# A change to a kernel

A Trainium2 kernel in raw Bass. Each change is traced through the code before it is run; then its result is given, and at the end why.

## The inputs

From the reference program:

~~~python
D_MODEL = 1024
BATCH = 1
SEQ = 512
DEPTH = 1
GRID_W = 64
CTX_LEN = 256
H_RET = 4
RET_DK = 128
RET_DV = 128
RET_W = H_RET * RET_DV
H_GDN = 4
GDN_DK = 128
GDN_DV = 128
GDN_W = H_GDN * GDN_DV
SHORT_CONV = 3
CHUNK = 128
ROPE_BASE = 10000.0
N_STATE = 2 * RET_W + 2 * GDN_W + 4 * H_GDN
N_QUERY = 2 * RET_W + 2 * GDN_W + 2 * D_MODEL
N_IN = N_STATE + N_QUERY
N_EXPERTS = 64
TOP_K = 8
N_GROUPS = 8
TOPK_GROUPS = 4
D_EXPERT = 256
D_SHARED = 256
ROUTED_SCALE = 2.5
EXPERT_BLOCK = 128
EPS = 1e-6
D_MIX = D_MODEL
CONV_CH = D_MIX // 2
CONV_WIDTH = 31
N_HEADS = 8
HEAD_DIM = (D_MIX - CONV_CH) // N_HEADS
ATTN_W = N_HEADS * HEAD_DIM
NA_ROWS = 8
NA_COLS = 16
QB_W = 16
KB_W = 32
N_EXPERTS_2 = 16
D_EXPERT_2 = 2048
EC_FACTOR = 2
N_MOD = 6
NEG_INF = -1e30
W_IN_COLS = 2 * CONV_CH + 3 * ATTN_W
_drawn_inputs = setup_inputs
def setup_inputs(seed=0):
    out = dict(first_inputs(seed))
    for name, value in second_inputs(seed + 1).items():
        if name != "x":
            out[name + "_2"] = value
    return out
def setup_inputs(seed=0):
    import zlib
    import numpy as np
    out = dict(_drawn_inputs(seed))
    spreads = {}
    factors = {'norm_mix_post': 3.65,
     'norm_ffn_post': 5.486,
     'ret_gn_w': 4.362,
     'gdn_norm_w': 4.1,
     'ctx_2': 3.268,
     'b_mod_2': 4.5,
     'norm_mix_g_2': 8.0,
     'conv_b_2': 8.0,
     'conv_ln_g_2': 8.0,
     'conv_ln_b_2': 8.0,
     'rpb_2': 8.0,
     'norm_ffn_g_2': 8.0}
    for name, (base, spread) in spreads.items():
        noise = np.random.default_rng([zlib.crc32(name.encode()), seed]).standard_normal(out[name].shape)
        drawn = base * np.exp(spread * noise) if base else spread * noise
        out[name] = jnp.asarray(drawn.astype(out[name].dtype))
    for name, factor in factors.items():
        out[name] = (out[name] * factor).astype(out[name].dtype)
    return out
~~~

## The kernel

This version passes the check below. Parts that the changes do not touch are left out, as marked.

~~~python
from contextlib import ExitStack
import concourse.bass as bass
import numpy as np
from concourse import mybir
ALU = mybir.AluOpType
ACT = mybir.ActivationFunctionType
F32 = mybir.dt.float32
I32 = mybir.dt.int32
U32 = mybir.dt.uint32
AX = mybir.AxisListType.X
EPS = 1e-6
NX, NC = 4, 2
# ... lines 13 to 26 left out
        same = (r64 // (2 * s)) == (c64 // (2 * s))
# ... lines 28 to 51 left out
    cols, at = {}, 0
# ... lines 53 to 55 left out
    return np.concatenate([np.asarray(v, np.float32) for v in t.values()], 1), cols
# ... lines 57 to 61 left out
def band_tables():
    band, row, column = [], [], []
# ... lines 64 to 71 left out
    rows = [grouped(g, 2) for g in range(7)]
    return np.stack([64 * r + c for r, c in rows], 1).astype(np.int32)
CONSTS, CCOLS = mask_tables()
NCONST = CONSTS.shape[1]
class Signal:
    def __init__(self, sem, unit):
        self.sem, self.unit, self.n, self.table, self.total = sem, unit, 0, {}, None
    def up(self, *step):
        self.n += self.unit
        assert self.total is None or self.n <= self.table[step], (step, self.n)
        if self.total is None:
            self.table[step] = self.n
        return self.sem, self.unit
    def at(self, *step):
        return self.sem, self.table[step] if self.total is not None else 0
    def now(self):
        return self.sem, self.n
# ... lines 89 to 105 left out
class Area:
    def __init__(self, arena, lo, hi):
        self.arena, self.at, self.hi = arena, lo, hi
    def __call__(self, n):
        a = self.at
        self.at += n
        assert self.at <= self.hi, (self.at, self.hi)
        return self.arena[:, a:a + n]
def per_row(ap, n, m):
    return ap.rearrange("p (n o) -> p n o", o=1).broadcast_to([128, n, m])
def per_col(ap, n):
    return ap.rearrange("p (o m) -> p o m", o=1).broadcast_to([128, n, ap.shape[1]])
def heads(ap):
    return ap.rearrange("p (h n) -> p h n", h=4)
def hs(h):
    return slice(h * 128, (h + 1) * 128)
class Kernel:
    W = 53100
    def __init__(self, nc, ctx, I, out):
        self.nc, self.I, self.out = nc, I, out
        self.S = Signals(nc, ctx)
        self.arena = ctx.enter_context(nc.sbuf_tensor("arena", [128, self.W], F32))
        self.ps = [ctx.enter_context(nc.psum_tensor(f"b{i}", [128, 512], F32)) for i in range(8)]
        cst = Area(self.arena, 0, self.W)
        self.CT = cst(NCONST)
        self.C = {k: self.CT[:, a:a + n] for k, (a, n) in CCOLS.items()}
        self.ident = self.C["ident"]
        self.C["iota64"] = self.C["iota"][:, 0:64]
        self.X0 = cst.at
        self.X = cst(4096).rearrange("p (t d) -> p t d", t=4)
        self.R0 = cst.at
        self.G1, self.A2, self.S2, self.G2 = cst(1024), cst(1024), cst(1024), cst(1024)
        self.msb = cst(1536).rearrange("p (b n) -> p b n", b=3)
# ... lines 139 to 143 left out
        self.eps = self.tiny(1)
# ... lines 145 to 155 left out
    def tiny(self, n):
        self.small_at += n
        assert self.small_at <= 1024
        return self.small[:, self.small_at - n:self.small_at]
class Norm:
    def __init__(self, K, name, tiles, bufs, trash, ssc, dstT, banks, shared=True):
        self.shared = shared
        self.K, self.name, self.tiles, self.bufs, self.trash = K, name, tiles, bufs, trash
        self.ssc, self.dstT, self.banks = ssc, dstT, banks
        S = K.S
        self.mm, self.dve, self.act, self.pool = S("norm_mm"), S("norm_dve"), S("norm_act"), S("norm_pool")
    def bank(self, i, half):
        return self.K.ps[self.banks[(2 * i + half) % len(self.banks)]]
    def square(self, e, i):
        n, r = self.name, self.ssc[:, i:i + 1]
        e.wait_ge(*self.act.now())
        e.activation(self.trash, self.tiles[i][0], ACT.Square, accum_out=r).then_inc(*self.act.up(n, "sq", i))
        e.wait_ge(*self.act.at(n, "sq", i))
        e.activation(r, r, ACT.Sqrt, bias=self.K.eps, scale=1.0 / 1024).then_inc(*self.act.up(n, "rms", i))
    def scale(self, e, i):
        n, nb, r = self.name, len(self.bufs), self.ssc[:, i:i + 1]
        src, A, _, _ = self.tiles[i]
        e.wait_ge(*self.act.at(n, "rms", i))
        e.reciprocal(r, r).then_inc(*self.dve.up(n, "rms", i))
        e.wait_ge(*self.dve.at(n, "rms", i))
        if i >= nb:
            e.wait_ge(*self.mm.at(n, i - nb, 1))
        e.scalar_tensor_tensor(out=self.bufs[i % nb], in0=src, scalar=r, in1=A, op0=ALU.mult, op1=ALU.mult).then_inc(*self.dve.up(n, "scaled", i))
# ... lines 184 to 186 left out
        e.tensor_tensor(b, b, self.tiles[i][2], ALU.add).then_inc(*(self.pool if self.shared else self.dve).up(n, "row", i))
    def row(self, e, i):
        e.wait_ge(*(self.pool if self.shared else self.dve).at(self.name, "row", i))
    def transpose(self, e, i):
        n, nb, N = self.name, len(self.bufs), len(self.banks)
        self.row(e, i)
        for half in range(2):
            before = 2 * i + half - N
            if before >= 0:
                e.wait_ge(*(self.dve if self.shared and before % 2 else self.act).at(n, *self.last(before % 2), before // 2))
            for q in range(4):
                x = e.transpose(self.bank(i, half)[:, hs(q)], self.bufs[i % nb][:, hs(half * 4 + q)], self.K.ident)
            x.then_inc(*self.mm.up(n, i, half))
    def last(self, half):
        return ("out",) if self.shared or half else ("first",)
    def out_act(self, e, i):
        n, col = self.name, self.tiles[i][3]
        for half in range(1 if self.shared else 2):
            e.wait_ge(*self.mm.at(n, i, half))
            e.activation(self.dstT[:, half * 4:half * 4 + 4, col:col + 128], heads(self.bank(i, half)[:, :]),
                         ACT.Copy).then_inc(*self.act.up(n, *self.last(half), i))
    def out_dve(self, e, i):
        n, col = self.name, self.tiles[i][3]
        e.wait_ge(*self.mm.at(n, i, 1))
        e.tensor_copy(self.dstT[:, 4:8, col:col + 128], heads(self.bank(i, 1)[:, :])).then_inc(*self.dve.up(n, "out", i))
# ... lines 212 to 232 left out
    def out(self, e, i):
        e.wait_ge(*self.act.at(self.name, "out", i))
        if self.shared:
            e.wait_ge(*self.dve.at(self.name, "out", i))
    def done(self, e):
        self.out(e, len(self.tiles) - 1)
class Rows:
    def __init__(self, K, name, rows, gains, banks):
        self.K, self.name, self.rows, self.gains, self.banks = K, name, rows, gains, banks
        S = K.S
        self.mm, self.dve, self.act = S("rows_mm"), S("rows_dve"), S("rows_act")
    def spread(self, e, n):
        N = len(self.banks)
        _, j, sel, _, _ = self.rows[n]
# ... lines 247 to 256 left out
        dst, _, _, gain, _ = self.rows[n]
# ... lines 258 to 262 left out
    def take_dve(self, e, n):
        dst, _, _, gain, plus = self.rows[n]
        if gain is not None:
            for h in range(2):
                cs = slice(h * 512, (h + 1) * 512)
# ... lines 268 to 271 left out
    def done(self, e):
        for n, row in enumerate(self.rows):
            last = all((r[3] is None) != (row[3] is None) for r in self.rows[n + 1:])
            if last:
                e.wait_ge(*(self.act if row[3] is None else self.dve).at(self.name, n, 1))
def first_rows(K):
    S, C, I, ps, msb, HT = K.S, K.C, K.I, K.ps, K.msb, K.HT
    rows_at = K.area(K.R0, K.R0 + 4096)
    hb, trash = [rows_at(1024) for _ in range(3)], rows_at(1024)
    low, high = K.area(K.keep1, K.keep1 + 17716), K.area(K.keep1 + 27708)
# ... lines 282 to 287 left out
    mm, dve, act_ = S("first_mm"), S("first_dve"), S("first_act")
    tiles = [K.X[:, i, :] for i in range(4)] + [cx[:, i, :] for i in range(2)]
    K.first = dve
    x_rows = I["x"].rearrange("(t p) d -> p t d", p=128)
    pairs = lambda ap: ap.rearrange("p (n o) -> p n o", o=2)
    def bank(i, half):
        return ps[2 + (2 * i + half) % 6]
# ... lines 295 to 326 left out
    def out_act(e, i):
        e.wait_ge(*mm.at("T", i, 0))
        e.activation(HT[:, 0:4, i * 128:i * 128 + 128], heads(bank(i, 0)[:, :]), ACT.Copy).then_inc(*act_.up("out", i))
    def out_dve(e, i):
        e.wait_ge(*mm.at("T", i, 1))
        e.tensor_copy(HT[:, 4:8, i * 128:i * 128 + 128], heads(bank(i, 1)[:, :])).then_inc(*dve.up("out", i))
# ... lines 333 to 348 left out
            e.tensor_copy(msb[r, 0, :], ps[0][r, :]).then_inc(*dve.up("row", g))
# ... lines 350 to 393 left out
def projections(K):
    S, C, I, ps, HT = K.S, K.C, K.I, K.ps, K.HT
    ar = K.area(K.keep1)
    K.FM = FM = ar(12 * 772).rearrange("p (b n) -> p b n", b=12)
    K.RK = RK = ar(3072).rearrange("p (t n) -> p t n", t=6)
    K.RV = RV = ar(3072).rearrange("p (t n) -> p t n", t=6)
    K.RQ = RQ = ar(2048).rearrange("p (t n) -> p t n", t=4)
    GABf = ar(96)
    K.GAB = GABf.rearrange("p (t n) -> p t n", t=6)
    K.keep2 = ar.at
# ... lines 404 to 410 left out
    K.lg, K.alog, K.dtb = lgs[:, 0:8], lgs[:, 8:16], lgs[:, 16:24]
    came_w = [S.dma("win0"), S.dma("win1")]
    came_ab, came_cw, came_lg = S.dma("wab"), S.dma("convw"), S.dma("decays")
    mm, dve, act_, pool_ = S("proj_mm"), S("proj_dve"), S("proj_act"), S("proj_pool")
    K.proj_act, K.proj_dve, K.proj_pool, K.came_lg = act_, dve, pool_, came_lg
    SC = 128.0 ** -0.5
    groups = []
# ... lines 418 to 425 left out
    for ci, (kind, M, tiles) in enumerate((("rk", RK, 6), ("rv", RV, 6)), 4):
        groups += [(kind, ci, M[:, t, :], t, "A") for t in range(tiles)]
    of = lambda ci: [i for i, g in enumerate(groups) if g[1] == ci]
# ... lines 429 to 440 left out
        for i, (kind, ci, dst, where, _) in enumerate(groups):
# ... lines 442 to 471 left out
    def take_act(e, i):
        e.wait_ge(*mm.at(i))
        e.activation(groups[i][2], ps[i % 8][:, 0:width(i)], ACT.Copy,
                     scale=SC if groups[i][0] == "rk" else 1.0).then_inc(*act_.up("out", i))
# ... lines 476 to 518 left out
    K.wrq, K.came_wrq = wr[0], came_w[0]
    K.rope_k = Rope(K, "k", RK)
    K.rope_q = Rope(K, "q", RQ)
    return pe, dve_, act, pool, sp
class Rope:
    def __init__(self, K, name, M):
        C, S = K.C, K.S
# ... lines 526 to 537 left out
        e.tensor_tensor(self.t1, u[2], u[1], ALU.subtract).then_inc(*v.up(n, "first"))
        e.tensor_tensor(self.t2, self.t2, u[0], ALU.add).then_inc(*v.up(n, "done"))
# ... lines 540 to 544 left out
class ModRows:
    def __init__(self, K, mring, mres):
        S, I = K.S, K.I
        self.K, self.mring = K, mring
# ... lines 549 to 554 left out
        self.mm, self.dve = S("modrow_mm"), S("modrow_dve")
# ... lines 556 to 564 left out
        _, bm, _, b, dst = self.blocks[j]
# ... lines 566 to 576 left out
        _, _, _, b, dst = self.blocks[j]
# ... lines 578 to 597 left out
def by_heads(K):
    S, FM, ps = K.S, K.FM, K.ps
    ar = K.area(K.keep2)
    ar(128), ar(36)
    K.KT = KT = ar(3072).rearrange("p (h n) -> p h n", h=4)
    K.QT = QT = ar(2048).rearrange("p (h n) -> p h n", h=4)
    K.KM = KM = ar(3072).rearrange("p (t n) -> p t n", t=6)
    K.VM = VM = ar(3072).rearrange("p (t n) -> p t n", t=6)
    K.keep3 = ar.at
# ... lines 607 to 609 left out
    SC = 128.0 ** -0.5
    mm, dve, act_, pool_ = S("heads_mm"), S("heads_dve"), S("heads_act"), S("heads_pool")
    K.heads_mm, K.heads_dve, K.heads_act, K.heads_pool = mm, dve, act_, pool_
    col = lambda t: 1 + 128 * t if t < 4 else 515 + 128 * (t - 4)
    groups = [("v", t) for t in range(6)] + [("k", t) for t in range(6)] + [("q", t) for t in range(4)]
# ... lines 615 to 692 left out
        for name, M, tiles, last in (("k", KM, 6, 11), ("q", GQ, 4, 15)):
# ... lines 694 to 709 left out
def retention(K):
    S, C, ps = K.S, K.C, K.ps
# ... lines 712 to 722 left out
    K.keep4 = ar.at
    ra = K.area(K.R0, K.R0 + 4096)
    K.RO = RO = ra(2048).rearrange("p (t n) -> p t n", t=4)
    K.GO = ra(2048).rearrange("p (t n) -> p t n", t=4)
# ... lines 727 to 729 left out
    K.LA = LA = K.tiny(48).rearrange("p (t n) -> p t n", t=6)
    K.BE = BE = K.tiny(48).rearrange("p (t n) -> p t n", t=6)
# ... lines 732 to 734 left out
    mm, dve, act_, pool_ = S("ret_mm"), S("ret_dve"), S("ret_act"), S("ret_pool")
    K.ret = (mm, dve, act_, pool_)
    orders = ((4, 5, 0, 1, 2, 3), (5, 4, 3, 2, 1, 0))
    T = [("kt", t) for t in range(6)] + [("qt", t) for t in range(4)]
    groups = T + [("scan", s, d) for s in range(5) for d in range(2)]
    groups += [("sc", 0), ("sc", 1), ("o", 0), ("sc", 2), ("o", 1), ("sc", 3), ("o", 2), ("o", 3)]
    bank = {g: ps[i % 7] for i, g in enumerate(groups)}
# ... lines 742 to 795 left out
        e.activation(CD, lg, ACT.Exp, scale=128.0).then_inc(*act_.up("cd"))
# ... lines 797 to 805 left out
        e.activation(w1, w1, ACT.Exp, scale=-1.0).then_inc(*act_.up("exp"))
# ... lines 807 to 815 left out
        e.tensor_tensor(DT, DT, per_col(C["up"], 4), ALU.mult).then_inc(*dve.up("dt", 0))
# ... lines 817 to 885 left out
def delta_rule(K):
    S, C, ps = K.S, K.C, K.ps
# ... lines 888 to 917 left out
    first = {}
# ... lines 919 to 985 left out
    def pe_small(e, n, u):
        s, d, t = units[n]
        B = sets[n % 3]
        X, XT, P, BT = B["XX"][:, 0:256], B["XX"][:, 256:512], B["A"][:, 0:256], B["BT"]
# ... lines 990 to 1017 left out
    def pe_large(e, n, u):
        s, d, t = units[n]
        B = sets[n % 3]
# ... lines 1021 to 1076 left out
    def act_small(e, n, kind, lv):
        s, d, t = units[n]
        B = sets[n % 3]
# ... lines 1080 to 1088 left out
    def act_large(e, n, ph):
        s, d, t = units[n]
        B = sets[n % 3]
# ... lines 1092 to 1125 left out
    def dve_small(e, n, ph):
        s, d, t = units[n]
        B = sets[n % 3]
        XX = B["XX"]
# ... lines 1130 to 1154 left out
    def dve_large(e, n, ph):
        s, d, t = units[n]
        B = sets[n % 3]
# ... lines 1158 to 1214 left out
    def pool_small(e, n, ph):
        s, d, t = units[n]
        B = sets[n % 3]
# ... lines 1218 to 1233 left out
    def pool_large(e, n, ph):
        s, d, t = units[n]
        B = sets[n % 3]
# ... lines 1237 to 1253 left out
def mixer_out(K):
    S, C, I, ps, HT, X = K.S, K.C, K.I, K.ps, K.HT, K.X
# ... lines 1256 to 1511 left out
    def dve_(e):
# ... lines 1513 to 1540 left out
        for t in range(4):
            for c in range(2):
                for kind, at in (("ro", 0), ("go", 1024)):
                    cs = slice(at + c * 512, at + (c + 1) * 512)
                    e.wait_ge(*mm.at(kind, t, c))
                    e.tensor_tensor(GT[:, t, cs], GT[:, t, cs], bank[kind, t, c][:, :], ALU.mult).then_inc(*dve.up(kind, t, c))
                cs = slice(c * 512, (c + 1) * 512)
# ... lines 1548 to 1604 left out
def experts(K):
    S, C, I, ps = K.S, K.C, K.I, K.ps
    H2T = K.H2T
# ... lines 1608 to 1616 left out
    wrt = ar(512).rearrange("p (k n) -> p k n", k=8)
# ... lines 1618 to 1630 left out
    GS, KP, KQ, V8, IX, IXf, RS = ar(32), ar(32), ar(32), ar(32), ar(32), ar(32), ar(4)
    NR, CAPB, D, G1, G2, H, Z = (ar(64) for _ in range(7))
# ... lines 1633 to 1637 left out
    E0, TB, GI, WS = (later(160) for _ in range(4))
# ... lines 1639 to 1926 left out
    def weights(e):
        e.tensor_tensor(tke(TMP), tke(OH), byk(SC_), ALU.mult).then_inc(*dve.up("picked"))
        e.wait_ge(*dve.now())
        e.tensor_reduce(WK, o3(TMP), AX, ALU.add).then_inc(*dve.up("w", 0))
        e.wait_ge(*dve.now())
        e.tensor_reduce(RS, WK.rearrange("p (t k) -> p t k", t=4), AX, ALU.add).then_inc(*dve.up("w", 1))
        e.wait_ge(*dve.now())
        e.reciprocal(RS, RS).then_inc(*dve.up("w", 2))
        e.wait_ge(*dve.now())
        e.tensor_scalar(RS, RS, 2.5, None, ALU.mult).then_inc(*dve.up("w", 3))
        e.wait_ge(*dve.now())
        e.tensor_tensor(WK.rearrange("p (t k) -> p t k", t=4), WK.rearrange("p (t k) -> p t k", t=4), per_row(RS, 4, 8),
                        ALU.mult).then_inc(*dve.up("w", 4))
# ... lines 1940 to 2170 left out
def combine(K):
    S, ps, X = K.S, K.ps, K.X
# ... lines 2173 to 2192 left out
    def act(e):
        begin(e)
        for t in range(4):
# ... lines 2196 to 2200 left out
            e.activation(r, r, ACT.Sqrt, bias=K.eps, scale=1.0 / 1024).then_inc(*act_.up("rms", t))
# ... lines 2202 to 2208 left out
    def square(e, t):
        e.wait_ge(*dve.at("x", t))
        norm_x.square(e, t)
    def total(e, t):
# ... lines 2213 to 2219 left out
        e.tensor_tensor(YB[t], YA[t], K.G2, ALU.mult).then_inc(*dve.up("gained", t))
    def residual(e, t):
        r = ss2[:, 16 + t:17 + t]
        e.wait_ge(*act_.at("rms", t))
        e.reciprocal(r, r).then_inc(*dve.up("rms", t))
        e.wait_ge(*dve.now())
        e.scalar_tensor_tensor(out=X[:, t, :], in0=YB[t], scalar=r, in1=X[:, t, :], op0=ALU.mult, op1=ALU.add).then_inc(*dve.up("x", t))
# ... lines 2227 to 2242 left out
def projections2(K):
# ... lines 2244 to 2259 left out
    none = K.arena[:, none_at:none_at + 256]
    whole = lambda h: K.arena[:, table_at[h]:table_at[h] + 768]
    def bias(h, v):
        a = table_at[h] + 256 * v
# ... lines 2264 to 2270 stand in the diff
    came_pairs, kept_v, K.came_vp = S.dma("convw"), S.dma("wrt"), S.dma("xg0")
    wr = [ar(4096), ar(4096), K.area(K.keep1 + 12504)(4096)]
    came_cw, K.came_ln, came_gain = S.dma("convw2"), S.dma("lnr"), S.dma("gains2")
# ... lines 2274 to 2277 left out
    K.rows_b2 = rows = Rows(K, "block2b", [(K.G1, 2, "selx", None, 0.0), (K.S2, 3, "selx", None, 0.0), (K.G2, 5, "selx", None, 0.0),
# ... lines 2279 to 2284 left out
    number = {g: i for i, g in enumerate(order)}
    by = lambda i: dve if groups[i][0] == "vc" else act_
    def sp(e):
        for ci in range(5):
            if ci == 2:
                norm.done(e)
# ... lines 2291 to 2294 left out
            if ci == 2:
                e.dma_start(cw, I["convw_2"]).then_inc(*came_cw.up())
                e.dma_start(lnc, I["lnc_2"]).then_inc(*K.came_ln.up())
# ... lines 2298 to 2302 left out
        for t in range(4):
            e.wait_ge(*act_.at("out", number["v", t]))
            e.dma_start(K.vd[t * 128:(t + 1) * 128, :], VT[:, t, :]).then_inc(*kept_v.up("values", t))
# ... lines 2306 to 2349 left out
    def out(e, i):
        kind, _, where = groups[i]
        p = ps[i % 8]
        if kind == "vc":
            return
        if (kind, where) in (("v", 2), ("v", 3)):
            for n in range(2 * where - 4, 2 * where - 2):
                rows.take_act(e, n)
        e.wait_ge(*mm.at(i))
        if kind == "sg":
            e.activation(VC[:, where, 15:527], p[:, :], ACT.Sigmoid).then_inc(*act_.up("out", i))
        elif kind == "q":
            e.activation(by_groups(QF[:, where, :]), by_rows(p[:, :]), ACT.Copy, scale=-0.125).then_inc(*act_.up("out", i))
        elif kind == "k":
            e.activation(by_groups(KF[:, where, :]), by_rows(p[:, :]), ACT.Copy).then_inc(*act_.up("out", i))
        else:
            e.activation(VT[:, where, :], p[:, :], ACT.Copy).then_inc(*act_.up("out", i))
# ... lines 2367 to 2415 left out
def attention(K):
# ... lines 2417 to 2426 left out
    low, z_ = K.tiny(32), K.tiny(32)
    m4, v4 = K.tiny(4), K.tiny(4)
# ... lines 2429 to 2496 left out
    def values(e, n):
# ... lines 2498 to 2518 left out
    def act(e):
# ... lines 2520 to 2543 left out
        for b in range(4):
            e.wait_ge(*mm.at("back", b))
            e.activation(YCT[:, b, :], ps[4 + (b + 1) % 4][:, :], ACT.Silu, bias=K.lnc[:, 4 + b:5 + b],
                         scale=K.lnc[:, b:b + 1]).then_inc(*act_.up("yc", b))
        ya(e, 3)
    def take(e, n):
        e.wait_ge(*mm.at("spread", n, 0))
        if n >= 2:
            e.wait_ge(*mm.at("values", n - 2))
        e.activation(PT[n % 2][:, 0, :, :], heads(ps[0][:, :]), ACT.Copy).then_inc(*act_.up("pt", n, 0))
    def ya(e, c):
        if c == 0:
            e.wait_ge(*act_.at("sq", 3))
        e.wait_ge(*mm.at("values", 4 * c + 3))
        e.activation(YAT[:, c, :].rearrange("p (r g c) -> p g r c", r=8, g=8),
                     ps[2 + c % 2][:, :].rearrange("p (g r c) -> p g r c", r=8, g=8), ACT.Copy).then_inc(*act_.up("ya", c))
    def dve_(e):
        for n in range(N + 1):
# ... lines 2562 to 2567 left out
            if n == 0:
                e.wait_ge(*act_.at("ym", 3))
                e.tensor_scalar(m4, m4, -1.0 / 512, None, ALU.mult).then_inc(*dve.up("mean"))
            if n == 7:
                e.wait_ge(*act_.at("std"))
                e.reciprocal(v4, v4).then_inc(*dve.up("rstd"))
            if 8 <= n < 12:
                t = n - 8
                e.wait_ge(*dve.at("rstd"))
                e.tensor_scalar(YM[:, t, :], YM[:, t, :], m4[:, t:t + 1], v4[:, t:t + 1], ALU.add, ALU.mult).then_inc(*dve.up("normed", t))
        for i in range(2):
            spread_out(e, N - 1, i)
    def lowest(e, n):
# ... lines 2581 to 2587 left out
        for i in range(2):
            h = 2 * c + i
            if b == 0:
                e.wait_ge(*proj_dve.at("table", h))
            e.tensor_tensor_reduce(out=halves(SB[n % 3][:, i, :]), in0=halves(score(n, i)[:, :]), in1=K.bias(h, KINDS[b]),
                                   scale=1.0, scalar=3.0e38, op0=ALU.add, op1=ALU.min,
                                   accum_out=low[:, 2 * n + i:2 * n + i + 1]).then_inc(*dve.up("low", n, i))
    def divided(e, n):
        z = z_[:, 2 * n:2 * n + 2]
        e.wait_ge(*act_.at("exp", n, 1))
        e.reciprocal(z, z).then_inc(*dve.up("z", n))
# ... lines 2599 to 2602 left out
    def spread_out(e, n, i):
        e.wait_ge(*mm.at("spread", n, i))
        if n >= 2:
            e.wait_ge(*mm.at("values", n - 2))
# ... lines 2607 to 2613 stand in the diff
    under = K.area(K.keep1 + 16504)
    K.H2Tf, K.H2a, K.wrt2 = under(4096), under(2048), under(128)
    K.after2 = under.at
# ... lines 2617 to 2625 stand in the diff
    groups = [("o", t, c) for t in range(4) for c in range(2)]
    def bank(g):
        return 5 + (2 * g[1] + g[2]) % 3
    def pe(e):
        for i, g in enumerate(groups):
# ... lines 2631 to 2636 left out
            if i == 0:
                e.wait_ge(*K.att[2].at("yc", 3))
            for k in range(4):
# ... lines 2640 to 2688 stand in the diff
    return pe, dve_, act, pool, nothing
def experts2(K):
    S, C, I, ps, X = K.S, K.C, K.I, K.ps, K.X
# ... lines 2692 to 2696 left out
    SIL = ar(1024).rearrange("p (c n) -> p c n", c=2)
# ... lines 2698 to 2702 left out
    XG, XSf = ar(1024), ar(1024)
    XS = XSf.rearrange("p (k n) -> p k n", k=8)
    msbf = K.msb.rearrange("p b n -> p (b n)")
# ... lines 2706 to 2723 stand in the diff
    came_xg = [S.dma("xs0"), S.dma("xs1")]
    sent = S.dma("out")
    mm, dve, act_, pool_ = S("ec_mm"), S("ec_dve"), S("ec_act"), S("ec_pool")
# ... lines 2727 to 2736 left out
    at = {u: i for i, u in enumerate(pieces)}
# ... lines 2738 to 2742 left out
    back_to.update({g: ps[free_banks[i % 7]] for i, g in enumerate(late)})
    reused = {g: late[i - 7] for i, g in enumerate(late) if i >= 7}
    def opened(e):
        all_of(e, *K.mix2)
        K.rows_b2.done(e)
    def rows_out(e):
        for t in range(4):
            e.wait_ge(*norm.pool.at("ffn2", "row", t))
            e.dma_start(K.h2d[t * 128:(t + 1) * 128, :], K.H2[t]).then_inc(*kept.up(t))
        e.dma_start(tokens, I["tokens_2"]).then_inc(*came_gf.up("tokens"))
        e.dma_start(gfin, I["gfin_2"]).then_inc(*came_gf.up("gfin"))
    def sp(e):
        all_of(e, *K.att)
        e.dma_start(K.wrt2, I["w_rt_2"].rearrange("p k n -> p (k n)")).then_inc(*K.came_wr2.up())
        for i, (kind, n, q, *part) in enumerate(pieces):
            if i == 4:
                opened(e)
            if i == 5:
                rows_out(e)
            if i == 7:
                e.wait_ge(*pool_.at("g2h", 1))
            if i == 8:
                e.wait_ge(*mm.at("route", 3))
# ... lines 2766 to 2768 left out
            if part:
                e.dma_start(slots[place][part[0]], weight[:, part[0] * 2048:part[0] * 2048 + 2048]).then_inc(*came[place].up("w", i))
            elif whole[place] is None:
# ... lines 2772 to 2778 stand in the diff
        for t in range(4):
            e.wait_ge(*dve.at("final", t))
            e.dma_start(K.out[0, t * 128:(t + 1) * 128, :], X[:, t, :]).then_inc(*sent.up(t))
        for s in S.by.values():
            if s.total:
                e.wait_ge(*s.end())
    def weights(e, u):
        i = at[u]
        e.wait_ge(*came[i % NR].at("w", i))
# ... lines 2788 to 2797 stand in the diff
            r = slice(64 * o, 64 * o + 64)
            e.matmul(ps[6][r, 0:16], IXf, K.ident[0:16, 0:16], start=True, stop=True, skip_group_check=True)
            e.matmul(ps[6][r, 16:32], TOPV, K.ident[0:16, 0:16], start=True, stop=True, skip_group_check=True)
            x = e.matmul(ps[6][r, 32:40], IXf, eye[:, o, :], start=True, stop=True, skip_group_check=True)
        x.then_inc(*mm.up("columns"))
        e.wait_ge(*dve.at("columns"))
# ... lines 2804 to 2831 left out
    def tokens_T(e, q):
        e.wait_ge(*came_xg[q % 2].at(q))
        for half in range(2):
# ... lines 2835 to 2838 left out
            x.then_inc(*mm.up("tokens", q, half))
    def gate_up(e, n, twos):
        q = n // 2
        e.wait_ge(*act_.at("tokens", q))
        e.wait_ge(*dve.at("tokens", q))
# ... lines 2844 to 2869 left out
    def back(e, n):
        e.wait_ge(*dve.at("st", n))
        e.wait_ge(*dve.at("y", n))
        for t in range(4):
            for hf in range(2):
# ... lines 2875 to 2882 left out
                elif n:
                    e.wait_ge(*dve.at("add", n - 1, 3, hf))
                    if n % 2 == 1:
                        e.wait_ge(*(dve if hf else act_).at("tokens", n // 2))
                else:
                    e.wait_ge(*(dve if hf else act_).at("tokens", 0))
                r = slice(64 * hf, 64 * hf + 64)
# ... lines 2890 to 2898 stand in the diff
                if n:
                    e.wait_ge(*dve.at("hid", n - 1, 1))
                e.wait_ge(*mm.at("piece", ("g", n, 3)))
                for c in range(2):
# ... lines 2903 to 2909 stand in the diff
            e.activation((XG, XSf)[t % 2], X[:, t, :], ACT.Square, accum_out=r).then_inc(*act_.up("sq", t))
            e.wait_ge(*act_.now())
            e.activation(r, r, ACT.Sqrt, bias=K.eps, scale=1.0 / 1024).then_inc(*act_.up("rms", t))
    def tokens_act(e, q):
        if q:
            e.wait_ge(*mm.at("piece", ("u", 2 * q - 1, 3)))
        e.wait_ge(*mm.at("tokens", q, 0))
        e.activation(XS[:, 0:4, :], heads(ps[6][:, :]), ACT.Copy).then_inc(*act_.up("tokens", q))
    def tokens_dve(e, q):
        if q:
            e.wait_ge(*mm.at("piece", ("u", 2 * q - 1, 3)))
        e.wait_ge(*mm.at("tokens", q, 1))
# ... lines 2922 to 2949 stand in the diff
        e.tensor_copy(W16, ps[6][:, 16:32]).then_inc(*dve.up("columns"))
        e.wait_ge(*came_gf.end())
        tokens_dve(e, 0)
        for n in range(17):
# ... lines 2954 to 2961 left out
            if n > 0:
                q = n - 1
                for t in range(4):
                    for hf in range(2):
                        o = X[:, t, hf * 512:(hf + 1) * 512]
# ... lines 2967 to 2976 left out
    def hidden(e, n):
# ... lines 2978 to 2980 left out
        for c in range(2):
            e.wait_ge(*act_.at("silu", n, c))
            e.tensor_tensor(HID[:, c, :], SIL[:, c, :], ps[2 + c][:, :], ALU.mult).then_inc(*dve.up("hid", n, c))
    def weighted(e, q):
        if q >= 2:
            e.wait_ge(*mm.at("back", q - 2, 3, 1))
        else:
            e.wait_ge(*pool_.at("g2h", 1))
        e.tensor_scalar(ST[q % 2], tokens, ID16[:, q:q + 1], W16[:, q:q + 1], ALU.is_equal, ALU.mult).then_inc(*dve.up("st", q))
        e.wait_ge(*mm.at("piece", [u for u in pieces if u[:2] == ("d", q)][-1]))
        e.tensor_tensor(Y2[q % 2], sums[q][:, :], G2h, ALU.mult).then_inc(*dve.up("y", q))
    def final(e, t):
        r = ss2[:, 12 + t:13 + t]
        e.wait_ge(*act_.at("rms", t))
        e.reciprocal(r, r).then_inc(*dve.up("rms", t))
        e.wait_ge(*dve.now())
# ... lines 2997 to 3008 stand in the diff
            if q:
                e.wait_ge(*mm.at("tokens", q - 1, 1))
            e.indirect_dma_start(XG, None, K.h2d, off(IDP.bitcast(U32)[:, q:q + 1])).then_inc(*came_xg[q % 2].up(q))
# ... lines 3012 to 3043 left out
def layouts(i):
    f = lambda k: np.asarray(i[k])
    A = {"consts": CONSTS}
# ... lines 3047 to 3079 left out
    A["w_in"] = A["w_in"].reshape(12, 128, 4096)
    A["w_rt"] = kp(f("w_router")[0])
    A["rbias"] = rows(f("router_bias")[0]).reshape(128, 64)
    def gu(g, u):
        g, u = (m.reshape(-1, 8, 128, 2, 128) for m in (g, u))
        return np.stack([g, u], 4).reshape(-1, 8, 128, 512).transpose(0, 2, 1, 3)
    A["w_gus"] = gu(f("w_sh_gate"), f("w_sh_up"))[0]
    A["w_gu"] = gu(f("w_gate")[0], f("w_up")[0])
    dn = lambda m: m.reshape(-1, 2, 128, 1024).transpose(0, 2, 1, 3)
# ... lines 3089 to 3094 left out
    A["gains_2"] = rows(f("norm_mix_g_2")[0], f("norm_ffn_g_2")[0], f("norm_final_g_2"))
    A["tokens_2"] = np.broadcast_to(np.arange(512, dtype=np.float32), (128, 512))
    A["gfin_2"] = rows(f("norm_final_g_2")).reshape(128, 1024)
    w = f("w_in_2")[0]
# ... lines 3099 to 3105 stand in the diff
    A["pairs_2"] = pair_rows()
    wo = kq(f("w_out_2")[0])
    A["w_out_2"] = np.stack([wo[:, :, :512], wo[:, :, 512:]])
    A["w_rt_2"] = kp(f("w_router_2")[0])
    pieces = lambda m, n: m.reshape(16, 4, n, 128, -1).transpose(0, 1, 3, 2, 4).reshape(16, 4, 128, 4096)
# ... lines 3111 to 3123 left out
~~~

## The check

Each version is built for the chip and then run in the instruction-level simulator with its race detector on. The run must end, and the outputs must be finite and agree with the reference within bounds. A version can fail by a data race, a semaphore race, a deadlock, NaN or inf, wrong values, a read of memory that it has not written, or a refusal by the build. The simulator fills memory that was never written with NaN and refuses most reads of bytes that still belong to an earlier tile.

## Change 1, to the kernel above

~~~diff
--- before.py
+++ after.py
@@ -2264,7 +2264,7 @@
         m = (none_at - a) // 256
         return K.arena[:, a:none_at + 256].rearrange("p (a n) -> p a n", n=256)[:, 0:m + 1:m, :]
     K.bias = bias
-    K.lnc = lnc = K.tiny(8)
+    K.lnc = lnc = K.tiny(16)
     K.VP = [VT[:, g, :] for g in range(4)] + [gain[:, 0:512], gain[:, 512:1024], K.arena[:, K.keep5 + 11264:K.keep5 + 11776]]
     came_r, came_m = [S.dma(f"rpb{i}") for i in range(4)], S.dma("gnw")
     pairs = K.tiny(7).bitcast(I32)
@@ -2607,7 +2607,7 @@
         e.tensor_copy(PT[n % 2][:, i, :, :], heads(ps[i][:, :])).then_inc(*dve.up("pt", n, i))
     return pe, dve_, act, pool, sp
 def mixer_out2(K):
-    S, ps, X = K.S, K.ps, K.X
+    S, ps, X, msb = K.S, K.ps, K.X, K.msb
     YAT, YCT, wo = K.YAT, K.YCT, K.wo
     lsc = K.CY.rearrange("p b n -> p (b n)")
     otmp = [lsc[:, 0:512], lsc[:, 512:1024]]
@@ -2617,9 +2617,20 @@
     K.H2b = K.arena[:, 128:2176]
     K.H2 = [K.H2a[:, 0:1024], K.H2a[:, 1024:2048], K.H2b[:, 0:1024], K.H2b[:, 1024:2048]]
     H2T, wrt = K.H2Tf.rearrange("p (k n) -> p k n", k=8), K.wrt2.rearrange("p (k n) -> p k n", k=8)
+    WA, WS = (under(128).rearrange("p (k n) -> p k n", k=8) for _ in range(2))
+    AE = under(512)[0:16, :]
+    LOWV, LOWr, LOWf, PICK = (under(64)[0:16, :] for _ in range(4))
+    used = Area(K.arena, 2176, NCONST)
+    K.G2h = G2h = used(512)
+    AF, EXf = (used(64).rearrange("p (t n) -> p t n", t=4) for _ in range(2))
+    TOPV, IXr, IXf = used(64)[0:16, :], used(64)[0:16, :], used(64)[0:16, :]
+    K.TOPV, K.IXf = TOPV, IXf
+    a2c, s2c, wsum, c16 = K.tiny(8), K.tiny(8), K.tiny(16), K.tiny(16)
+    m4, v4, spare = K.tiny(4), K.tiny(4), [K.tiny(1) for _ in range(2)]
+    per_n = lambda ap: ap.rearrange("p (k o) -> p k o", o=1).broadcast_to([128, 8, 16])
     K.came_wr2 = S.dma("wrt2")
     mm, dve, act_ = S("out2_mm"), S("out2_dve"), S("out2_act")
-    route_mm = S("ec_mm")
+    ec_mm, ec_dve, ec_act, ec_pool = S("ec_mm"), S("ec_dve"), S("ec_act"), S("ec_pool")
     K.mix2 = (mm, dve, act_)
     K.norm_f = norm = Norm(K, "ffn2", [(X[:, t, :], K.A2, K.S2, t * 128) for t in range(4)], K.H2, lsc[:, 1024:2048],
                            K.ss2[:, 8:12], H2T, range(4))
@@ -2640,49 +2651,179 @@
                 e.matmul(p[:, :], YCT[:, k, hs(t)], wo[c][:, k, :], start=(k == 0), stop=False)
             if i == 0:
                 e.wait_ge(*K.att[2].at("ya", 3))
+            if t and c == 0:
+                turn(e, t - 1)
             for k in range(4):
                 x = e.matmul(p[:, :], YAT[:, k, hs(t)], wo[c][:, 4 + k, :], start=False, stop=(k == 3))
             x.then_inc(*mm.up(*g))
-            if g[1]:
-                if g[2]:
-                    norm.transpose(e, g[1] - 1)
-                elif g[1] > 1:
-                    route(e, g[1] - 2)
-        route(e, 2)
-        norm.transpose(e, 3)
+            if i == 0:
+                columns(e)
+            if i == 1:
+                e.wait_ge(*dve.at("wsum"))
+                e.matmul(ps[4][:, 96:112], K.C["ones"], wsum, start=True, stop=True, skip_group_check=True).then_inc(*mm.up("c16"))
+            if t and c == 0:
+                route(e, t - 1)
+            if g == ("o", 2, 1):
+                affinity_T(e, 0)
+        turn(e, 3)
         route(e, 3)
+        affinity_T(e, 1)
+    def columns(e):
+        for m, j in enumerate((4, 3)):
+            for k in range(8):
+                g, b = (2 * j + k // 4) % 4, (2 * j + k // 4) // 4
+                r, at = slice(32 * g, 32 * g + 2), 64 + 16 * m + 2 * k
+                x = e.matmul(ps[4][:, at:at + 2], msb[r, b, hs(k % 4)], K.ident[r, 32 * g:32 * g + 2], start=True, stop=True,
+                             skip_group_check=True)
+        x.then_inc(*mm.up("columns"))
+    def turn(e, t):
+        e.wait_ge(*dve.at("x", t, 1))
+        for half in range(2):
+            if t >= 2:
+                e.wait_ge(*(dve if half else act_).at("turned", t - 2))
+            for q in range(4):
+                x = e.transpose(ps[(2 * t + half) % 4][:, hs(q)], X[:, t, hs(4 * half + q)], K.ident)
+            x.then_inc(*mm.up("turn", t, half))
     def route(e, t):
-        norm.out(e, t)
-        if t == 0:
-            e.wait_ge(*K.came_wr2.at())
+        e.wait_ge(*act_.at("turned", t))
+        e.wait_ge(*dve.at("turned", t))
         for k in range(8):
-            x = e.matmul(ps[4][:, t * 16:t * 16 + 16], H2T[:, k, hs(t)], wrt[:, k, :], start=(k == 0), stop=(k == 7))
-        x.then_inc(*route_mm.up("route", t))
+            x = e.matmul(ps[4][:, t * 16:t * 16 + 16], H2T[:, k, hs(t)], WA[:, k, :], start=(k == 0), stop=(k == 7), skip_group_check=True)
+        x.then_inc(*ec_mm.up("route", t))
+    def affinity_T(e, h):
+        e.wait_ge(*ec_dve.at("aff", h))
+        if h:
+            e.wait_ge(*ec_dve.at("affT", 0))
+        for t in range(2):
+            x = e.transpose(ps[4][0:16, 256 + 128 * t:384 + 128 * t], AF[:, 2 * h + t, :], K.ident)
+        x.then_inc(*ec_mm.up("affT", h))
     def act(e):
         all_of(e, *K.att)
-        for t in range(4):
+        for t in range(3):
             e.wait_ge(*dve.at("x", t, 1))
             norm.square(e, t)
-            if t:
-                norm.out_act(e, t - 1)
-        norm.out_act(e, 3)
+            turned_act(e, t)
+            if t == 1:
+                exponential(e, 0)
+                e.activation(spare[0], K.eps, ACT.Sqrt, bias=K.eps, scale=1.0).then_inc(*act_.up("table", 0))
+        turned_act(e, 3)
+        norm.square(e, 3)
+        e.activation(spare[1], K.eps, ACT.Exp).then_inc(*act_.up("table", 1))
+        exponential(e, 1)
+    def turned_act(e, t):
+        e.wait_ge(*mm.at("turn", t, 0))
+        e.activation(H2T[:, 0:4, hs(t)], heads(ps[2 * t % 4][:, :]), ACT.Copy).then_inc(*act_.up("turned", t))
+    def turned_dve(e, t):
+        e.wait_ge(*mm.at("turn", t, 1))
+        e.tensor_copy(H2T[:, 4:8, hs(t)], heads(ps[(2 * t + 1) % 4][:, :])).then_inc(*dve.up("turned", t))
+    def exponential(e, h):
+        z = EXf[:, 2 * h:2 * h + 2, :]
+        e.wait_ge(*ec_dve.at("shifted", h))
+        e.activation(z, z, ACT.Exp).then_inc(*ec_act.up("exp", h))
+    def residual(e, t, c):
+        g, cs = ("o", t, c), slice(c * 512, (c + 1) * 512)
+        e.wait_ge(*mm.at(*g))
+        e.tensor_tensor(otmp[c], ps[bank(g)][:, :], K.G1[:, cs], ALU.mult).then_inc(*dve.up(*g))
+        e.wait_ge(*dve.now())
+        e.tensor_tensor(X[:, t, cs], X[:, t, cs], otmp[c], ALU.add).then_inc(*dve.up("x", t, c))
+    def weights(e):
+        e.wait_ge(*mm.at("columns"))
+        at = ps[4][:, 64:96].rearrange("p (m k o) -> p m k o", m=2, o=2)
+        e.scalar_tensor_tensor(out=a2c, in0=at[:, 0, :, 0], scalar=1.0, in1=K.lnc[:, 8:16], op0=ALU.add, op1=ALU.mult).then_inc(*dve.up("a2c"))
+        e.tensor_copy(s2c, at[:, 1, :, 0]).then_inc(*dve.up("s2c"))
+        e.wait_ge(*K.came_wr2.at())
+        e.wait_ge(*dve.at("s2c"))
+        e.tensor_tensor(WA, wrt, per_n(a2c), ALU.mult).then_inc(*dve.up("wa"))
+        e.tensor_tensor(WS, wrt, per_n(s2c), ALU.mult).then_inc(*dve.up("ws"))
+        e.wait_ge(*dve.at("ws"))
+        e.tensor_reduce(wsum, WS.rearrange("p k n -> p n k"), AX, ALU.add).then_inc(*dve.up("wsum"))
+    def shifted(e, h):
+        z, m = EXf[:, 2 * h:2 * h + 2, :], m4[:, 2 * h:2 * h + 2]
+        e.wait_ge(*ec_mm.at("route", 2 * h + 1))
+        for t in (2 * h, 2 * h + 1):
+            e.scalar_tensor_tensor(out=EXf[:, t, :], in0=ps[4][:, t * 16:t * 16 + 16], scalar=norm.ssc[:, t:t + 1], in1=c16,
+                                   op0=ALU.mult, op1=ALU.add).then_inc(*ec_dve.up("logits", t))
+        e.wait_ge(*ec_dve.now())
+        e.tensor_reduce(m, z, AX, ALU.max).then_inc(*ec_dve.up("top", h))
+        e.wait_ge(*ec_dve.now())
+        e.tensor_tensor(z, z, per_row(m, 2, 16), ALU.subtract).then_inc(*ec_dve.up("shifted", h))
+    def affinity(e, h):
+        z, v = EXf[:, 2 * h:2 * h + 2, :], v4[:, 2 * h:2 * h + 2]
+        e.wait_ge(*ec_act.at("exp", h))
+        e.tensor_reduce(v, z, AX, ALU.add).then_inc(*ec_dve.up("z", h))
+        e.wait_ge(*ec_dve.now())
+        e.reciprocal(v, v).then_inc(*ec_dve.up("rz", h))
+        e.wait_ge(*ec_dve.now())
+        e.tensor_tensor(AF[:, 2 * h:2 * h + 2, :], z, per_row(v, 2, 16), ALU.mult).then_inc(*ec_dve.up("aff", h))
+    def affinity_rows(e, h):
+        e.wait_ge(*ec_mm.at("affT", h))
+        e.tensor_copy(AE[:, 256 * h:256 * h + 256], ps[4][0:16, 256:512]).then_inc(*ec_dve.up("affT", h))
+    def best(e, h, rounds):
+        rows = AE[:, 256 * h:256 * h + 256]
+        for i in rounds:
+            top, ix = ((TOPV, IXr), (LOWV, LOWr))[h]
+            top, ix = top[:, 8 * i:8 * i + 8], ix.bitcast(U32)[:, 8 * i:8 * i + 8]
+            e.wait_ge(*ec_dve.now())
+            e.max(top, rows).then_inc(*ec_dve.up("best", h, i))
+            e.wait_ge(*ec_dve.now())
+            e.max_index(ix, top, rows).then_inc(*ec_dve.up("index", h, i))
+            e.match_replace(rows, top, rows, -1.0).then_inc(*ec_dve.up("struck", h, i))
+    def merged(e):
+        e.wait_ge(*ec_dve.now())
+        e.tensor_copy(LOWf, LOWr.bitcast(U32)).then_inc(*ec_dve.up("low"))
+        e.tensor_tensor(PICK, TOPV, LOWV[:, ::-1], ALU.is_ge).then_inc(*ec_dve.up("pick"))
+        e.wait_ge(*ec_dve.now())
+        e.tensor_tensor(TOPV, TOPV, LOWV[:, ::-1], ALU.max).then_inc(*ec_dve.up("values"))
+        e.tensor_scalar(LOWf, LOWf, 256.0, None, ALU.add).then_inc(*ec_dve.up("tokens"))
+        e.wait_ge(*ec_dve.now())
+        e.tensor_tensor(IXf, IXf, LOWf[:, ::-1], ALU.subtract).then_inc(*ec_dve.up("apart"))
+        e.wait_ge(*ec_dve.now())
+        e.tensor_tensor(IXf, IXf, PICK, ALU.mult).then_inc(*ec_dve.up("picked"))
+        e.wait_ge(*ec_dve.now())
+        e.tensor_tensor(IXf, IXf, LOWf[:, ::-1], ALU.add).then_inc(*ec_dve.up("indices"))
     def dve_(e):
         all_of(e, *K.att)
         K.rows_b2.done(e)
-        for g in groups:
-            _, t, c = g
-            cs = slice(c * 512, (c + 1) * 512)
-            e.wait_ge(*mm.at(*g))
-            e.tensor_tensor(otmp[c], ps[bank(g)][:, :], K.G1[:, cs], ALU.mult).then_inc(*dve.up(*g))
-            e.wait_ge(*dve.now())
-            e.tensor_tensor(X[:, t, cs], X[:, t, cs], otmp[c], ALU.add).then_inc(*dve.up("x", t, c))
-            if c:
-                norm.scale(e, t)
-                if t:
-                    norm.out_dve(e, t - 1)
-        norm.out_dve(e, 3)
+        residual(e, 0, 0)
+        weights(e)
+        residual(e, 0, 1)
+        norm.scale(e, 0)
+        e.wait_ge(*mm.at("c16"))
+        e.tensor_copy(c16, ps[4][:, 96:112]).then_inc(*dve.up("c16"))
+        for t in (1, 2):
+            turned_dve(e, t - 1)
+            residual(e, t, 0)
+            if t == 2:
+                shifted(e, 0)
+                affinity(e, 0)
+            residual(e, t, 1)
+            norm.scale(e, t)
+        affinity_rows(e, 0)
+        best(e, 0, (0, 1))
+        turned_dve(e, 2)
+        residual(e, 3, 0)
+        best(e, 0, (2, 3))
+        residual(e, 3, 1)
+        best(e, 0, (4,))
+        turned_dve(e, 3)
+        norm.scale(e, 3)
+        best(e, 0, (5,))
+        shifted(e, 1)
+        best(e, 0, (6,))
+        affinity(e, 1)
+        best(e, 0, (7,))
+        e.wait_ge(*ec_dve.now())
+        e.tensor_copy(IXf, IXr.bitcast(U32)).then_inc(*ec_dve.up("high"))
+        affinity_rows(e, 1)
+        best(e, 1, range(8))
+        merged(e)
     def pool(e):
         all_of(e, *K.att)
+        K.rows_b2.done(e)
+        for o in range(2):
+            r = slice(64 * o, 64 * o + 64)
+            e.tensor_copy(G2h[r, :], K.G2[r, o * 512:(o + 1) * 512]).then_inc(*ec_pool.up("g2h", o))
+            e.wait_ge(*ec_pool.now())
         norm.shifts(e)
     def nothing(e):
         pass
@@ -2706,18 +2847,16 @@
     gfin, tokens = msbf[:, 512:1536], msbf[:, 0:512]
     used = Area(K.arena, 128, NCONST)
     used(2048)
-    G2h = used(512)
-    AF, EXf = (used(64).rearrange("p (t n) -> p t n", t=4) for _ in range(2))
-    TOPV, IXr, IXf = used(64)[0:16, :], used(64)[0:16, :], used(64)[0:16, :]
+    G2h = K.G2h
+    TOPV, IXf = K.TOPV, K.IXf
+    used(512 + 128 + 192)
     ID16, W16, IDP = used(16), used(16), used(8)
     late4, rest, rest2 = ar(4096), ar(2048), ar(2048)
     whole = [*slots, late4, None, None, K.arena[:, K.R0:K.R0 + 4096], K.H2Tf]
     slots = [x is not None and (x[:, 0:2048], x[:, 2048:4096]) for x in whole]
     slots[5], slots[6] = (rest, K.H2b), (rest2, K.H2a)
     NR = len(slots)
-    m4, v4 = K.tiny(4), K.tiny(4)
-    spare = [K.tiny(1), K.tiny(1)]
-    AE = SIL[0:16, 0, :]
+    spare = K.tiny(1)
     ss2 = K.ss2
     came_gf, kept = S.dma("late2"), S.dma("h2rows2")
     came = [S.dma(f"ring{i}") for i in range(NR)]
@@ -2772,7 +2911,6 @@
                 e.dma_start(slots[place][0], weight[:, 0:2048]).then_inc(*came[place].up("half", i))
                 if i == 5:
                     all_of(e, kept)
-                    norm.done(e)
                 e.dma_start(slots[place][1], weight[:, 2048:4096]).then_inc(*came[place].up("w", i))
             else:
                 e.dma_start(whole[place], weight).then_inc(*came[place].up("w", i))
@@ -2788,10 +2926,6 @@
         return slots[i % NR]
     def pe(e):
         opened(e)
-        e.wait_ge(*dve.at("aff"))
-        for t in range(4):
-            x = e.transpose(ps[5][0:16, hs(t)], AF[:, t, :], K.ident)
-        x.then_inc(*mm.up("affT"))
         e.wait_ge(*dve.at("indices"))
         eye = K.ident[0:16, 0:16].rearrange("p (q o) -> p o q", o=2)
         for o in range(2):
@@ -2890,9 +3024,6 @@
                 e.matmul(back_to[n, t, hf][:, :], ST[n % 2][r, hs(t)], Y2[n % 2][r, :], start=True, stop=True).then_inc(*mm.up("back", n, t, hf))
     def act(e):
         opened(e)
-        e.activation(spare[0], K.eps, ACT.Exp).then_inc(*act_.up("table", 0))
-        e.wait_ge(*dve.at("shifted"))
-        e.activation(EXf, EXf, ACT.Exp).then_inc(*act_.up("exp"))
         tokens_act(e, 0)
         for n in range(17):
             if n < 16:
@@ -2903,7 +3034,7 @@
                     e.activation(SIL[:, c, :], ps[c][:, :], ACT.Silu).then_inc(*act_.up("silu", n, c))
             if n % 2 and n < 15:
                 tokens_act(e, (n + 1) // 2)
-        e.activation(spare[1], K.eps, ACT.Sqrt, bias=K.eps, scale=1.0 / 1024).then_inc(*act_.up("table", 1))
+        e.activation(spare, K.eps, ACT.Sqrt, bias=K.eps, scale=1.0 / 1024).then_inc(*act_.up("table", 1))
         for t in range(4):
             r = ss2[:, 12 + t:13 + t]
             e.wait_ge(*dve.at("add", 15, t, 1))
@@ -2922,28 +3053,6 @@
         e.tensor_copy(XS[:, 4:8, :], heads(ps[7][:, :])).then_inc(*dve.up("tokens", q))
     def dve_(e):
         opened(e)
-        logits = ps[4][:, 0:64].rearrange("p (t n) -> p t n", t=4)
-        e.wait_ge(*mm.at("route", 3))
-        e.tensor_reduce(m4, logits, AX, ALU.max).then_inc(*dve.up("top"))
-        e.wait_ge(*dve.now())
-        e.tensor_tensor(EXf, logits, per_row(m4, 4, 16), ALU.subtract).then_inc(*dve.up("shifted"))
-        e.wait_ge(*act_.at("exp"))
-        e.tensor_reduce(v4, EXf, AX, ALU.add).then_inc(*dve.up("z"))
-        e.wait_ge(*dve.now())
-        e.reciprocal(v4, v4).then_inc(*dve.up("rz"))
-        e.wait_ge(*dve.now())
-        e.tensor_tensor(AF, EXf, per_row(v4, 4, 16), ALU.mult).then_inc(*dve.up("aff"))
-        e.wait_ge(*mm.at("affT"))
-        e.tensor_copy(AE, ps[5][0:16, :]).then_inc(*dve.up("affT"))
-        for i in range(8):
-            top, ix = TOPV[:, 8 * i:8 * i + 8], IXr.bitcast(U32)[:, 8 * i:8 * i + 8]
-            e.wait_ge(*dve.now())
-            e.max(top, AE).then_inc(*dve.up("best", i))
-            e.wait_ge(*dve.now())
-            e.max_index(ix, top, AE).then_inc(*dve.up("index", i))
-            e.match_replace(AE, top, AE, -1.0).then_inc(*dve.up("struck", i))
-        e.wait_ge(*dve.now())
-        e.tensor_copy(IXf, IXr.bitcast(U32)).then_inc(*dve.up("indices"))
         e.wait_ge(*mm.at("columns"))
         e.tensor_copy(IDP.bitcast(I32), ps[6][:, 32:40]).then_inc(*dve.up("pairs"))
         e.tensor_copy(ID16, ps[6][:, 0:16]).then_inc(*dve.up("id16"))
@@ -2997,12 +3106,6 @@
         e.wait_ge(*came_gf.end())
         e.scalar_tensor_tensor(out=X[:, t, :], in0=X[:, t, :], scalar=r, in1=gfin, op0=ALU.mult, op1=ALU.mult).then_inc(*dve.up("final", t))
     def pool(e):
-        opened(e)
-        e.wait_ge(*norm.pool.at("ffn2", "row", 3))
-        for o in range(2):
-            r = slice(64 * o, 64 * o + 64)
-            e.tensor_copy(G2h[r, :], K.G2[r, o * 512:(o + 1) * 512]).then_inc(*pool_.up("g2h", o))
-            e.wait_ge(*pool_.now())
         all_of(e, kept)
         e.wait_ge(*dve.at("pairs"))
         for q in range(8):
@@ -3099,7 +3202,7 @@
     A["w_in_2"] = np.stack([kp(w[:, c * 512:(c + 1) * 512]).reshape(128, 4096) for c in range(5)])
     cw = np.concatenate([f("conv_w_2")[0], f("conv_b_2")[0][None]])
     A["convw_2"] = cw.reshape(32, 4, 128).transpose(2, 1, 0)
-    A["lnc_2"] = np.concatenate([f("conv_ln_g_2")[0], f("conv_ln_b_2")[0]]).reshape(8, 128).T
+    A["lnc_2"] = np.concatenate([f("conv_ln_g_2")[0], f("conv_ln_b_2")[0], f("norm_ffn_g_2")[0]]).reshape(16, 128).T
     band, row, column = band_tables()
     A["rpb_2"] = f("rpb_2")[0][:, row, column].transpose(0, 2, 1, 3).reshape(8, 128, 768)
     A["valid_2"] = band.transpose(1, 0, 2).reshape(128, 768)
~~~

### Trace

1. Hunks in order.
- `lnc` grows from 8 to 16 columns.
- `mixer_out2` gains `WA`, `WS`, `AE`, `LOW*`, `PICK` out of `under`; `G2h`, `AF`, `EXf`, `TOPV`, `IXr`, `IXf` out of constants from column 2176; several `tiny` columns; and the `ec_*` signals.
- Its PE stream gains `columns`, `turn` and `affinity_T`, and its `route` changes (banks 0-3 and 4). Its ACT, DVE and Pool streams take over the router softmax, the top-64 and `g2h`.
- `experts2` reuses `G2h`, `TOPV`, `IXf`. It drops `norm.done`, its softmax, its top-64 and its `g2h`.
- `lnc_2` gains `norm_ffn_g_2`.

2. Algebra. The old router input was H2 = X·r·A2 + S2. The new logits are `ps[4]`·`ssc` + `c16`, with `WA = wrt * a2c`. `a2c` is (column + 1)·`lnc[:, 8:16]`, and `wsum` summed through `ones` gives S2·W. The layout is 512 + 512 + 1024 = 2048 = 16×128, so columns 8..15 are the gain per k. Attention still reads columns 0..7. The algebra agrees, provided `ones` is a plain [128,128] of ones; its table is left out.

3. `columns`. For m=0, j=4: 2j=8 and 9 give g=0,1 and b=2. For m=1, j=3: 6 and 7 give g=2,3 and b=1. Destinations run from 64 to 94, two wide. `weights` views 64:96 as (m k o) and takes o=0. `rows_b2` pairs `K.S2` with index 3, so m=1 is the shift. Whether row 32g is the one that `selx` picks, and whether row 32g+1 is finite, sits in omitted lines.

4. Do those small matmuls break a bank rule? Their operands start at partitions 0, 32, 64 and 96, and all write bank 4 with no wait between them. The Trainium skill (PSUM) warns that TensorE writes from different row tiles into one bank × quadrant can collide on silicon. The outputs are disjoint columns from one engine's ordered stream. Nothing printed shows the simulator treating this as a conflict, so it stays open as a risk.

5. Bank 4, PE against DVE. After `columns`, PE runs group (0,1) in bank 6, then waits for `wsum`, which follows both DVE reads. It then writes 96:112. Its next write is `route(0)`, which waits for `dve.at("turned", 0)`, behind the `c16` copy in the DVE stream. `shifted(0)` reads 0:32 after route 1. The next PE write, `affinity_T(0)`, waits for `aff 0`. `affinity_rows(0)` reads 256:512. The next write, `route(2)`, waits for DVE turned 2, issued after that read. `shifted(1)` reads after route 3, and `affinity_T(1)` waits for `aff 1`. No accumulation group is open when another start clears the bits, since each `route` runs its eight matmuls together.

6. Banks 0-3. turn(0) uses 0,1; turn(1) 2,3; turn(2) 0,1 after turned 0, ACT for half 0 and DVE for half 1; turn(3) 2,3 after turned 1. Residual groups use 5,6,7. `turn(0)` waits for x(0,1), which stands behind `all_of(e, *K.att)` on DVE. Bank 4's former ACT reader, yc 3, is waited for at i=0.

7. Could the streams lock?
- First trip: DVE residual(0,0), then columns; PE waits for `wsum`, which needs the router DMA, whose issuer waits only for attention.
- Middle: PE group (2,0) holds turn(1), needing x(1,1). route(1) needs ACT and DVE turned 1, both ahead of the waits on `shifted 0`. ACT stops at `exponential(0)`; DVE reaches `shifted(0)` after residual(2,0). DVE then waits for exp 0, and ACT for x(2,1). PE reaches affinity_T(0) after (2,1), needing `aff 0`.
- Last: turn(3) needs x(3,1). ACT does `turned_act(3)`, then square(3). DVE takes turned 3, then scale(3), `shifted(1)`, affinity(1), rows(1).
No cycle appears.

8. Same-engine reads on DVE. `c16` is covered by residual(1,0)'s `dve.now()`. `ssc` is covered by the `rms` wait in `scale`. `WS` has its own wait. `a2c` lies behind the `s2c` wait. `wa` precedes turned 0. In `merged`, each read of a fresh `LOWf`, `PICK` or `IXf` has a `now()` before it.

9. Merge. Top-64 of tokens 0..255 descending against `LOWV[:, ::-1]` ascending: the elementwise max of the two is the top 64 of the union. Index = (IXf − low)·pick + low, with low = local + 256. Correct for i=0 and i=63. The order is no longer sorted, but indices and values stay paired. Step −1 is a representable element step.

10. Removed waits. `g2h` used to come after row 3, and SP's i=7 DMA over `K.R0` waits only for `g2h 1`. Can it now overwrite `S2` or `A2` in use? `rows_out` at i=5 waits for pool rows 0..3, which follow every scale and shift, so no. H2a and H2b are guarded by `kept`. H2Tf at i=8 waits for route 3. `msb` is overwritten by `tokens_2` and `gfin_2` only after `opened`, which covers `columns`.

11. Memory placement. `K.after2 = under.at` is taken before the new `under` calls, so 128+128+512+4·64 = 1024 columns lie past it. Do the expert slots filled before `opened` start there? The start of `ar` in `experts2` is left out. The size equals `SIL` exactly, whose row already held `AE`. `SIL` is first written after tokens, hence after `indices`, so that overlay would be ordered. Likewise `ones` must lie outside 2176:2688, which Pool writes early. H2b's first write follows the c16 wait. The `tiny` total cannot be formed.

12. Names and signals. `("tokens",)` and `("tokens", q)` differ. `columns` in out2 and in ec are separate signals. Each ec signal is raised by one engine. Pool's gather still waits for `pairs`. The `used` skip, 512+128+192, matches the moved buffers.

13. Weighing. No printed line yields a certain fault. The riskiest new access is the early `K.G2h` write together with the lighter `g2h` wait; `e.wait_ge(*norm.pool.at("ffn2", "row", t))` in `rows_out` closes the latter. Remaining doubts are the placement of `ones`, the overlay past `after2` and the row-tile writes in bank 4. The forecast is a pass, with a race as the main alternative.

Verdict before the run: it passes the check (chance of passing: 73 in 100).

### Result

The version failed with a data race.

~~~text
PsumBankConflict: PSUM bank conflict (core 0): PE WRITE(b4) and the earlier PE WRITE(b4) both use PSUM bank 4, partitions 0-31, and nothing orders them: the earlier instruction is PE instruction #6475 and engine PE is only synchronized with PE instructions through #6463. PSUM collision: two Tensor Engine matmuls from different row tiles (stationary operands at SBUF partitions 0 and 32, tiling mode 32x128) write the same PSUM bank quadrant (partitions 0-127 and 0-127) without ordering. The PE array runs different row tiles of one tiling mode concurrently; on trn2 this is NRT error 1004 (PSUM_COLLISION) at 4 or more fp32 columns per matmul and silently wrong sums at 1-2 columns.
Prior Instruction I-8656 :  PE Matmult out=[dt.float32@b4_set+70:[[512, 128], [1, 2]]] in=[dt.float32@arena_set:[[53100, 2], [1, 2]], dt.float32@arena_set+12681:[[53100, 2], [1, 128]]] start_tensor_calc=True stop_tensor_calc=True tile_size=(32, 128) tile_position=(0, 0) 
Current Instruction I-8657 :  PE Matmult out=[dt.float32@b4_set+72:[[512, 128], [1, 2]]] in=[dt.float32@arena_set+1699232:[[53100, 2], [1, 2]], dt.float32@arena_set+1711497:[[53100, 2], [1, 128]]] start_tensor_calc=True stop_tensor_calc=True tile_size=(32, 128) tile_position=(32, 0) 
~~~

## Trying a fix

Step 4 found this. I-8656 at b4+70 is `columns` with m=0, k=3, row tile 0; I-8657 at b4+72 is k=4, row tile 32. PE must wait for each run of four before the next, at all three tile changes.

~~~diff
--- before.py
+++ after.py
@@ -2674,7 +2674,10 @@
                 g, b = (2 * j + k // 4) % 4, (2 * j + k // 4) // 4
                 r, at = slice(32 * g, 32 * g + 2), 64 + 16 * m + 2 * k
+                if k % 4 == 0:
+                    e.wait_ge(*mm.now())
                 x = e.matmul(ps[4][:, at:at + 2], msb[r, b, hs(k % 4)], K.ident[r, 32 * g:32 * g + 2], start=True, stop=True,
                              skip_group_check=True)
-        x.then_inc(*mm.up("columns"))
+                if k % 4 == 3:
+                    x.then_inc(*mm.up("columns", m, k // 4))
     def turn(e, t):
         e.wait_ge(*dve.at("x", t, 1))
@@ -2728,5 +2731,5 @@
         e.tensor_tensor(X[:, t, cs], X[:, t, cs], otmp[c], ALU.add).then_inc(*dve.up("x", t, c))
     def weights(e):
-        e.wait_ge(*mm.at("columns"))
+        e.wait_ge(*mm.at("columns", 1, 1))
         at = ps[4][:, 64:96].rearrange("p (m k o) -> p m k o", m=2, o=2)
         e.scalar_tensor_tensor(out=a2c, in0=at[:, 0, :, 0], scalar=1.0, in1=K.lnc[:, 8:16], op0=ALU.add, op1=ALU.mult).then_inc(*dve.up("a2c"))
~~~

Each run of four matmuls stays on one row tile, and PE waits for its last increment before the next tile starts. The waits look only backwards in PE's own stream, so no lock arises, and DVE waits for the fourth run. The later writes to bank 4 in `mixer_out2` contract over all 128 partitions. What may still show is a fault hidden so far: `ones` under the early `G2h` write, or the space past `K.after2`. Chance of passing: 74 in 100.

The patched version passed the check.

The run confirms that the three waits at the tile changes order the writes into bank 4, and it names no second fault, neither over `ones` nor past `K.after2`; the patched version was not run on a chip. The patch cures the fault. It gives up the overlap of row tiles within `columns`. The wait at m=0, k=0 is more than the fault needs: it only holds PE for group (0, 0).

## Why change 1 failed

The deciding rule is in the Trainium skill's PSUM page: TensorE writes from different row tiles of one tiling mode into one bank × quadrant need ordering. Queue order does not supply it, and disjoint columns do not help.

Before the change, bank 4's router writes took all 128 partitions as their contraction, so no second row tile came in.

On trn2 silicon, at one or two columns per matmul, the page measured silently wrong sums, not error 1004. This kernel on a chip was not run.

The trace in hindsight. Step 4 went wrong. It found the place, the four start partitions, the missing wait and the page's warning, then leaned on "The outputs are disjoint columns from one engine's ordered stream" and on nothing printed showing the simulator treating it as a conflict.

It let program order on TensorE and disjoint columns count against the hazard. The page's region is bank × quadrant, not address, and it even gives the outcome for one or two columns. Evaluating g and `at` for each consecutive pair would have turned the risk into a definite fault.

Step 5 checked bank 4 only for PE against DVE and for accumulation bits, so PE against PE was left to step 4. Step 13 then wrote "No printed line yields a certain fault", although the printed loop did, and ranked the row-tile writes as a leftover doubt.

The message names no second fault, and the patched version passed with its other parts as the change left them.

To carry over. When small matmuls take their stationary operand from different 32-partition groups, list row tile, bank and output quadrants for each pair that no wait orders, whether or not the two are consecutive: different row tiles of one tiling mode writing one bank × quadrant need ordering, or outputs in separate banks or quadrants, even on one queue and at disjoint columns.
